# A change to a kernel

A Trainium2 kernel in Tile. Each change is traced through the code before it is run; then its result is given, and at the end why.

## The inputs

From the reference program:

~~~python
D_MODEL = 1024
BATCH = 1
SEQ = 256
DEPTH = 2
D_MIX = D_MODEL
CONV_DIM = D_MIX // 4
CONV_K = 3
MLA_HEADS = 8
MLA_NOPE = 64
MLA_ROPE = 32
MLA_V = 64
MLA_Q_RANK = 384
MLA_KV_RANK = 256
LRU_DIM = D_MIX // 4
LRU_BLOCKS = 4
LRU_BW = LRU_DIM // LRU_BLOCKS
LRU_CONV_K = 4
LRU_C = 8.0
ROPE_THETA = 10000.0
Q_BLOCK = 128
D_FF = 3584
N_EXPERTS = 8
TOP_K = 2
N_DENSE = (DEPTH + 1) // 2
N_MOE = DEPTH // 2
DN_ALPHA = (2.0 * DEPTH) ** 0.25
DN_BETA = (8.0 * DEPTH) ** -0.25
LN_EPS = 1e-5
RMS_EPS = 1e-6
IN_SPLITS = (CONV_DIM, CONV_DIM, CONV_DIM, MLA_Q_RANK, MLA_KV_RANK, MLA_ROPE, LRU_DIM, LRU_DIM)
D_IN = sum(IN_SPLITS)
MIX_SPLITS = (CONV_DIM, MLA_HEADS * MLA_V, LRU_DIM)
kernel_name = "hymba_style_conv_mla_rglru_moe_encoder"
~~~

The reference program's inputs, by name, type and shape:

~~~text
x: float32 [1, 256, 1024]
ln_in_g: float32 [1024]
ln_in_b: float32 [1024]
w_in: float32 [2, 1024, 1952]
conv_w: float32 [2, 3, 256]
q_norm_g: float32 [2, 384]
w_uq: float32 [2, 384, 768]
kv_norm_g: float32 [2, 256]
w_ukv: float32 [2, 256, 1024]
lru_conv_w: float32 [2, 4, 256]
lru_conv_b: float32 [2, 256]
lru_wa: float32 [2, 2, 4, 64, 64]
lru_ba: float32 [2, 2, 256]
lru_wi: float32 [2, 2, 4, 64, 64]
lru_bi: float32 [2, 2, 256]
lru_lam: float32 [2, 2, 256]
mix_norm_g: float32 [2, 1024]
w_out: float32 [2, 1024, 1024]
ln1_g: float32 [2, 1024]
ln1_b: float32 [2, 1024]
dense_w_gate: float32 [1, 1024, 3584]
dense_w_up: float32 [1, 1024, 3584]
dense_w_down: float32 [1, 3584, 1024]
moe_w_router: float32 [1, 1024, 8]
moe_w_gate: float32 [1, 8, 1024, 3584]
moe_w_up: float32 [1, 8, 1024, 3584]
moe_w_down: float32 [1, 8, 3584, 1024]
ln2_g: float32 [2, 1024]
ln2_b: float32 [2, 1024]
~~~

## The kernel

This version passes the check below. Parts that the changes do not touch are left out, as marked.

~~~python
from contextlib import ExitStack
import numpy as np
import concourse.bass as bass
import concourse.tile as tile
from concourse import mybir
from concourse._compat import with_exitstack
from concourse.masks import make_identity
F32 = mybir.dt.float32
F32R = mybir.dt.float32r
I32 = mybir.dt.int32
AF = mybir.ActivationFunctionType
OP = mybir.AluOpType
AX = mybir.AxisListType
P = 128
D = 1024
S = 256
NB = S // P
DC = D // P
HEADS = 8
EXPERTS = 8
FB = 7
ALPHA = 4.0 ** 0.25
LN_EPS = 1e-5
RMS_EPS = 1e-6
# ... lines 25 to 30 stand in the diff
RING = 8
PIECES = 4
class Pair:
    def __init__(self, hi, lo):
        self.hi, self.lo = hi, lo
    def __getitem__(self, key):
        return Pair(self.hi[key], self.lo[key] if self.lo is not None else None)
@with_exitstack
def hybrid_encoder_kernel(ctx, tc, x_in, pp_in, lnr_in, tab_in, wa_in, wm_in, out):
    nc = tc.nc
    V, A, G, T = nc.vector, nc.scalar, nc.gpsimd, nc.tensor
    consts = ctx.enter_context(tc.tile_pool(name="consts", bufs=1))
    ring = ctx.enter_context(tc.tile_pool(name="ring", bufs=RING))
    pieces = ctx.enter_context(tc.tile_pool(name="pieces", bufs=PIECES))
    state = ctx.enter_context(tc.tile_pool(name="state", bufs=1))
    small = ctx.enter_context(tc.tile_pool(name="small", bufs=4))
    psum = ctx.enter_context(tc.tile_pool(name="psum", bufs=8, space=bass.MemoryType.PSUM))
    def mm(dst, lhsT, rhs, start, stop):
        if isinstance(lhsT, Pair):
            terms = [(lhsT.hi, rhs.hi)]
            if rhs.lo is not None:
                terms.append((lhsT.hi, rhs.lo))
            if lhsT.lo is not None:
                terms.append((lhsT.lo, rhs.hi))
        else:
            terms = [(lhsT, rhs)]
        for i, (a, b) in enumerate(terms):
            T.matmul(dst, lhsT=a, rhs=b, start=start and i == 0,
                     stop=stop and i == len(terms) - 1, skip_group_check=True)
    def bank(name):
# ... lines 61 to 67 stand in the diff
            cursor[1] = ring.tile([P, TILE], F32, name="w", tag="w")
# ... lines 69 to 81 stand in the diff
        nc.sync.dma_start(out=t, in_=x_in[b * P:(b + 1) * P, :])
# ... lines 83 to 114 stand in the diff
        V.tensor_scalar_add(ve, mv[:, 1:2], LN_EPS)
# ... lines 116 to 122 stand in the diff
        banks = [bank("xTp") for _ in range(4)]
        for b in range(NB):
            for q in range(4):
                for k in range(2):
                    c = 2 * q + k
                    T.transpose(banks[q][:, k * S + b * P:k * S + (b + 1) * P],
                                xs[b][:, c * P:(c + 1) * P], ident)
        for q in range(4):
            dh = hi[:, 2 * q:2 * q + 2, :].rearrange("p c t -> p (c t)")
            dl = lo[:, 2 * q:2 * q + 2, :].rearrange("p c t -> p (c t)")
            A.copy(dh, banks[q])
            V.tensor_tensor(dl, banks[q], dh.bitcast(F32), op=OP.subtract)
        return Pair(hi, lo)
    cdec = consts.tile([P, 8], F32, name="cdec")
    hbias = consts.tile([P, 2, 8], F32, name="hbias")
    def decay_consts():
        lam = consts.tile([P, 8], F32, name="lam")
        for l in range(2):
            o = l * PP_L
            V.tensor_scalar_mul(hbias[:, l, :], pp[:, o + PP_BA:o + PP_BA + 8], 0.5)
            V.tensor_scalar_mul(lam[:, 4 * l:4 * l + 4], pp[:, o + PP_LAM:o + PP_LAM + 4], -1.0)
        na = consts.tile([P, 8], F32, name="nabs")
        V.tensor_scalar_mul(na, lam, -1.0)
        V.tensor_tensor(na, na, lam, op=OP.min)
        base = consts.tile([P, 1], F32, name="ebase")
        V.memset(base, float(np.e))
        t = consts.tile([P, 8], F32, name="texp")
        G.tensor_tensor(t, base.to_broadcast([P, 8]), na, op=OP.pow)
        s = consts.tile([P, 8], F32, name="sat")
        V.tensor_scalar_add(s, t, 2.0)
        V.reciprocal(s, s)
        V.tensor_tensor(s, s, t, op=OP.mult)
        z = consts.tile([P, 8], F32, name="zat")
        V.tensor_tensor(z, s, s, op=OP.mult)
        acc = consts.tile([P, 8], F32, name="accat")
        V.tensor_scalar_mul(acc, z, 1.0 / 17.0)
        for k in (15, 13, 11, 9, 7, 5, 3):
            V.scalar_tensor_tensor(acc, acc, 1.0 / k, z, op0=OP.add, op1=OP.mult)
        V.scalar_tensor_tensor(acc, acc, 1.0, s, op0=OP.add, op1=OP.mult)
        V.tensor_scalar(lam, lam, 0.0, 2.0, op0=OP.max, op1=OP.mult)
        V.scalar_tensor_tensor(cdec, acc, 4.0, lam, op0=OP.mult, op1=OP.add)
    def rms_scale(sqs, n, name):
        pb = bank("rms_" + name)
        for b in range(NB):
            for i, s in enumerate(sqs):
                T.matmul(pb[:, b * P:(b + 1) * P], lhsT=s[:, b * P:(b + 1) * P], rhs=ones,
                         start=b == 0 and i == 0, stop=i == len(sqs) - 1, skip_group_check=True)
        ve = small.tile([P, NB], F32, name="rve", tag="rve")
        V.tensor_scalar(ve, pb[:, 0:NB * P:P], 1.0 / n, RMS_EPS, op0=OP.mult, op1=OP.add)
        rstd = small.tile([P, NB], F32, name="rrs_" + name, tag="rrs_" + name, bufs=1)
        G.tensor_tensor(rstd, ve, mhalf.to_broadcast([P, NB]), op=OP.pow)
        return rstd
    def bcast_cols(rstd, name):
        pb = bank("bc_" + name)
        for b in range(NB):
            T.matmul(pb[:, b * P:(b + 1) * P], lhsT=rstd[:, b:b + 1].to_broadcast([P, P]), rhs=ident,
                     start=b == 0, stop=True, skip_group_check=True)
        return pb[:, 0:S]
    def mixer(l, xT):
        o = l * PP_L
        def col(i):
            return pp[:, o + i:o + i + 1]
        with tc.tile_pool(name=f"mix{l}", bufs=1) as mx:
            def tmp(name, shape=(P, 512), tag="t", bufs=10):
                return mx.tile(list(shape), F32, name=name, tag=tag, bufs=bufs)
# ... lines 188 to 195 stand in the diff
                pr = half(name)
                A.activation(pr.hi, src, AF.Copy, scale=g)
                V.scalar_tensor_tensor(pr.lo, src, g, pr.hi.bitcast(F32), op0=OP.mult, op1=OP.subtract)
                return pr
            def square(name, src):
# ... lines 201 to 227 stand in the diff
            xc = tmp("xc", tag="xc", bufs=1)
# ... lines 229 to 283 stand in the diff
                    for i in range(2):
                        g0 = ((d * 2 + kind) * 2 + i) * P
                        T.matmul(pg[:, i * S:(i + 1) * S], lhsT=wgate[:, g0:g0 + P], rhs=xc[:, i * S:(i + 1) * S],
                                 start=i == 0, stop=True, skip_group_check=True)
                    t = tmp(f"th{kind}")
                    for i in range(2):
                        A.activation(t[:, i * S:(i + 1) * S], pg[:, i * S:(i + 1) * S], AF.Tanh,
                                     scale=0.5, bias=hbias[:, l, kind * 4 + d * 2 + i:kind * 4 + d * 2 + i + 1])
                    th.append(t)
                s = th[0]
                for i in range(2):
                    c = cdec[:, 4 * l + 2 * d + i:4 * l + 2 * d + i + 1]
# ... lines 296 to 317 stand in the diff
                            V.tensor_tensor_scan(h[:, sl], r[:, sl], u[:, sl], 0.0, op0=OP.mult, op1=OP.add)
# ... lines 319 to 332 stand in the diff
                    V.scalar_tensor_tensor(yi, yi, col(PP_MG + m0 + i), rb, op0=OP.mult, op1=OP.mult)
                    pr = half("yn")
                    A.copy(pr.hi, yi)
# ... lines 336 to 342 stand in the diff
                    T.matmul(ps[:, b * S:(b + 1) * S], lhsT=qs[h][:, b * P:(b + 1) * P], rhs=kt[:, h, :],
# ... lines 344 to 359 stand in the diff
                for j in range(NB):
                    for b in range(NB):
                        T.transpose(pt[:, j * S + b * P:j * S + (b + 1) * P],
                                    pe[:, b * S + j * P:b * S + (j + 1) * P], ident)
                pT = tmp("pT", tag="pT", bufs=2)
                A.copy(pT, pt)
                pTs[h] = pT
            yms, msq, po = [], [], [None]
            def values(h):
                k = h % 2
                if k == 0:
                    po[0] = bank("po")
                pT = pTs.pop(h)
                for j in range(NB):
                    T.matmul(po[0][64 * k:64 * k + 64, 0:S], lhsT=vt[:, j, h * 64:(h + 1) * 64],
                             rhs=pT[:, j * S:(j + 1) * S], start=j == 0, stop=j == NB - 1,
                             skip_group_check=True)
# ... lines 377 to 461 stand in the diff
                    mm(acc[b][k], hs[n][:, b * P:(b + 1) * P], ds[n][:, k * 512:(k + 1) * 512], first, last)
# ... lines 463 to 474 stand in the diff
                hp = fp.tile([P, 2, S], F32R, name="hp", tag="hp", bufs=5)
# ... lines 476 to 492 stand in the diff
            G.iota(iota, pattern=[[1, P]], base=0, channel_multiplier=0, allow_small_or_imprecise_dtypes=True)
            tri = mp.tile([P, P], F32, name="tri", bufs=1)
            G.affine_select(tri, ones, pattern=[[1, P]], base=0, channel_multiplier=-1,
                            compare_op=OP.is_gt, fill=0.0)
            lowm = mp.tile([P, 8, 8], F32, name="lowm", bufs=1)
            G.affine_select(lowm, ones[:, 0:64].rearrange("p (a b) -> p a b", a=8), pattern=[[1, 8], [-1, 8]],
                            base=0, channel_multiplier=0, compare_op=OP.is_gt, fill=0.0)
            xh, xl = [], []
            for b in range(NB):
                h = mp.tile([P, D], F32R, name=f"xh{b}", bufs=1)
                A.copy(h, xs[b])
                lo = mp.tile([P, D], F32R, name=f"xl{b}", bufs=1)
                V.tensor_tensor(lo, xs[b], h.bitcast(F32), op=OP.subtract)
                xh.append(h)
                xl.append(lo)
# ... lines 508 to 511 left out
            V.tensor_tensor(rwl, rw, rwh.bitcast(F32), op=OP.subtract)
            rwp = Pair(rwh, rwl)
            plg = bank("plg")
            for c in range(DC):
                mm(plg[0:EXPERTS, 0:S], rwp[:, c * EXPERTS:(c + 1) * EXPERTS], xT[:, c, :], c == 0, c == DC - 1)
# ... lines 517 to 526 left out
            nm = mp.tile([P, NB], F32, name="rnm", bufs=1)
# ... lines 528 to 530 left out
            for b in range(NB):
# ... lines 532 to 546 left out
                sm = mp.tile([P, 1], F32, name="rsm")
# ... lines 548 to 577 left out
            def gather(pair, shift):
# ... lines 579 to 585 left out
                for q in range(4):
# ... lines 587 to 595 left out
                    pv = pb.rearrange("p (c e s) -> p c e s", c=2, e=2)
# ... lines 597 to 618 left out
            def scatter(ohT, gs, py):
                y = state.tile([P, 2, D], F32R, name="y", tag="xT_hi")
                for k in range(2):
                    sl = slice(k * 512, (k + 1) * 512)
# ... lines 623 to 625 left out
                for b in range(NB):
                    for k in range(2):
                        sl = slice(k * 512, (k + 1) * 512)
# ... lines 629 to 632 left out
            def experts(shift):
# ... lines 634 to 641 left out
                for e in range(EXPERTS):
                    xg = work[e][0]
                    for fb in range(FB):
                        pgu = []
                        hp = None
                        for i in range(2):
                            pb = bank("gu")
                            for q in range(4):
                                w = piece()
                                for k in range(2):
                                    c = 2 * q + k
                                    mm(pb, xg[:, c, :], w[:, k * 512:(k + 1) * 512], c == 0, c == DC - 1)
                            pgu.append(pb)
                            if i == 0 and last is not None:
                                hp = turn(last[0])
                        h = mp.tile([P, 512], F32, name="h", tag="h", bufs=2)
                        A.activation(h, pgu[0], AF.Silu)
                        V.tensor_tensor(h, h, pgu[1], op=OP.mult)
                        if last is not None:
                            finish(hp, *last[1:])
                        if fb == 3 and e % 2 == 1 and e + 1 < EXPERTS:
                            work[e + 1], work[e + 2] = gather((e + 1, e + 2), shift)
                        if fb == 0:
                            py = [bank(f"py{k}") for k in range(2)]
# ... lines 666 to 668 left out
            cnt = nc.values_load(flag[0:1, 0:1], min_val=0, max_val=S,
                                 skip_runtime_bounds_check_because="at most every token is counted")
            with tc.If(cnt > P):
                stream.extend((wm_in, i) for i in range(wm_in.shape[0]))
                experts(P)
            for b in range(NB):
# ... lines 675 to 692 stand in the diff
def _moe_order():
    order, late = [], []
    for e in range(EXPERTS):
        for b in range(FB):
            order += [(e, b, i, q) for i in range(2) for q in range(4)]
# ... lines 698 to 700 left out
def _pack(x, ln_in_g, ln_in_b, w_in, conv_w, q_norm_g, w_uq, kv_norm_g, w_ukv, lru_conv_w, lru_conv_b,
          lru_wa, lru_ba, lru_wi, lru_bi, lru_lam, mix_norm_g, w_out, ln1_g, ln1_b, dense_w_gate,
          dense_w_up, dense_w_down, moe_w_router, moe_w_gate, moe_w_up, moe_w_down, ln2_g, ln2_b):
    f = np.float32
    def cols(v):
        return np.asarray(v).reshape(-1, P).T
# ... lines 707 to 710 left out
    pp.append(np.asarray(moe_w_router)[0].reshape(DC, P, EXPERTS).transpose(1, 0, 2).reshape(P, -1))
    pp = np.concatenate(pp, axis=1)
    lnr = np.stack([ln_in_g, ln_in_b, ln1_g[0], ln1_b[0], ln2_g[0], ln2_b[0],
                    ln1_g[1], ln1_b[1], ln2_g[1], ln2_b[1]])
    pos = np.arange(S, dtype=f)
    inv = (f(10000.0) ** (-np.arange(0, 32, 2, dtype=f) / f(32))).astype(f)
    ang = (pos[:, None] * inv[None, :]).astype(f)
# ... lines 718 to 727 stand in the diff
        n = w.shape[1] // P
        return w.reshape(DC, P, n, P).transpose(2, 1, 0, 3).reshape(n, P, PIECE)
    def moving(w):
        return w.reshape(-1, P, D)
    def tiles(ps):
        a = np.stack(ps)
        return a.reshape(-1, 2, P, PIECE).transpose(0, 2, 1, 3).reshape(-1, P, TILE)
    def pad(a):
        return np.concatenate([a, np.zeros((P, PIECE - a.shape[1]), f)], axis=1)
    def mixer_pieces(l):
        w = np.asarray(w_in[l])
        kr = w[:, 1408:1440]
        z = np.concatenate([w[:, 768:1408], kr, swapped(kr), np.zeros((D, 64), f), w[:, 1696:1952],
                            w[:, 1440:1696], w[:, 0:768]], axis=1)
        z = stationary(z)
        uq = np.asarray(w_uq[l]).reshape(384, HEADS, 96)
        uq = np.concatenate([uq, swapped(uq[..., 64:96])], axis=-1)
        uq = uq.reshape(3, P, 4, 2, P).transpose(2, 1, 3, 0, 4).reshape(4, P, 768)
        ukv = np.asarray(w_ukv[l]).reshape(256, HEADS, 128)
        uk = ukv[..., 0:64].reshape(2, P, 4, P).transpose(1, 2, 0, 3).reshape(P, 1024)
        uv = ukv[..., 64:128].reshape(2, P, 512).transpose(1, 0, 2).reshape(P, 1024)
        gates = np.zeros((P, 2, 2, 2, P), f)
        for d in range(2):
            for k, src in enumerate((lru_wa, lru_wi)):
                for n in range(4):
# ... lines 753 to 760 stand in the diff
    ffn = []
    for n in range(FB * 4):
        ffn += [wg[n], wu[n]] + ([wd[n - 1]] if n else [])
    ffn.append(wd[-1])
    wa = tiles(mixer_pieces(0) + ffn + mixer_pieces(1))
    wm = np.empty((EXPERTS * FB * 12, P, PIECE), f)
    order = _moe_order()
    where = {k: i for i, k in enumerate(order)}
    for i, w in enumerate((moe_w_gate, moe_w_up)):
        w = np.asarray(w)[0].reshape(EXPERTS, 4, 2, P, FB, 512)
        for e in range(EXPERTS):
            for b in range(FB):
                for q in range(4):
                    wm[where[e, b, i, q]].reshape(P, 2, 512)[...] = w[e, q, :, :, b].transpose(1, 0, 2)
    w = np.asarray(moe_w_down)[0].reshape(EXPERTS, FB, 4, P, D)
    for e in range(EXPERTS):
        for b in range(FB):
            for q in range(4):
                wm[where[e, b, 2, q]] = w[e, b, q]
    wm = wm.reshape(-1, 2, P, PIECE).transpose(0, 2, 1, 3).reshape(-1, P, TILE)
    return {"x": np.asarray(x).reshape(S, D), "pp": pp, "lnr": lnr, "tab": tab, "wa": wa,
            "wm": wm}
def kernel(**inputs):
# ... lines 784 to 788 left out
    for name, a in _pack(**{k: np.asarray(v) for k, v in inputs.items()}).items():
        a = np.ascontiguousarray(a)
        arrays[f"in_{name}_dram"] = a
        args.append(nc.dram_tensor(f"in_{name}_dram", a.shape, mybir.dt.from_np(a.dtype), kind="ExternalInput").ap())
    args.append(nc.dram_tensor("out_0_dram", (1, S, D), F32, kind="ExternalOutput").ap()[0])
# ... lines 794 to 797 left out
~~~

## The check

Each version is built for the chip and then run in the instruction-level simulator with its race detector on. The run must end, and the outputs must be finite and agree with the reference within bounds. A version can fail by a data race, a semaphore race, a deadlock, NaN or inf, wrong values, a read of memory that it has not written, or a refusal by the build. The simulator fills memory that was never written with NaN and refuses most reads of bytes that still belong to an earlier tile. Tile gives a tile its slot at its first write; tiles of one tag take their slots in the order in which the code first writes them, while other ready work may be reordered; a deadlock over slots is found when the kernel is built. The race detector takes semaphore waits and drains, with what follows from them, as order. Queue order serves between TensorE's matmuls and transposes, except in the row-tile case below; on another engine it does not order a compute instruction's write after an earlier compute instruction's read, whatever the distance. It also counts as data races, when nothing orders them, two engines on one PSUM bank and 32-partition quadrant, reads included; two matmuls from different row tiles of one tiling mode into one bank and quadrant; and two Pool instructions in which different Q7 cores both read or both write the same 16 partitions, the cores being counted from each operand's start partition. A wait on an engine's compute instruction covers its earlier compute instructions. Most reads of SBUF or PSUM bytes last written under another tensor's name are refused, padding included.

## Change 1, to the kernel above

~~~diff
--- before.py
+++ after.py
@@ -25,6 +25,7 @@
 TILE = 2048
 PIECE = 1024
 PP_CONVW, PP_QG, PP_KVG, PP_LCW, PP_LCB = 0, 6, 9, 11, 19
+MIX_KINDS = [PIECE] * 4 + [0] + [PIECE] * 8 + [768] * 2 + [PIECE] * 2 + [768] + [PIECE] * 2 + [768] + [PIECE] * 10
 PP_BA, PP_BI, PP_LAM, PP_MG, PP_L = 21, 25, 29, 33, 41
 PP_ROUTER = 2 * PP_L
 PP_N = PP_ROUTER + DC * EXPERTS
@@ -61,7 +62,9 @@
         return psum.tile([P, 512], F32, name=name, tag="bank")
     stream = [(wa_in, i) for i in range(wa_in.shape[0])] + [(wm_in, i) for i in range(wm_in.shape[0])]
     cursor = [0, None]
-    def raw_piece():
+    ready = []
+    kinds = MIX_KINDS + [PIECE] * (12 * FB) + MIX_KINDS
+    def load_piece():
         i, k = divmod(cursor[0], TILE // PIECE)
         if k == 0:
             src, j = stream[i]
@@ -69,13 +72,26 @@
             nc.sync.dma_start(out=cursor[1], in_=src[j])
         cursor[0] += 1
         return cursor[1][:, k * PIECE:(k + 1) * PIECE]
-    def piece(n=PIECE):
-        src = raw_piece()[:, :n]
-        hi = pieces.tile([P, PIECE], F32R, name="hi", tag="hi")
-        lo = pieces.tile([P, PIECE], F32R, name="lo", tag="lo")
-        A.copy(hi[:, :n], src)
-        V.tensor_tensor(lo[:, :n], src, hi[:, :n].bitcast(F32), op=OP.subtract)
-        return Pair(hi, lo)
+    def ahead(n, lo_engine=None):
+        while len(ready) < n:
+            kind = kinds[cursor[0]] if cursor[0] < len(kinds) else PIECE
+            src = load_piece()
+            if kind == 0:
+                ready.append(src)
+                continue
+            hi = pieces.tile([P, PIECE], F32R, name="hi", tag="hi")
+            lo = pieces.tile([P, PIECE], F32R, name="lo", tag="lo")
+            A.copy(hi[:, :kind], src[:, :kind])
+            (lo_engine or V).tensor_tensor(lo[:, :kind], src[:, :kind], hi[:, :kind].bitcast(F32), op=OP.subtract)
+            ready.append(Pair(hi, lo))
+    def take(look=PIECES - 1):
+        if not ready:
+            ahead(1)
+        w = ready.pop(0)
+        ahead(look)
+        return w
+    def piece():
+        return take(0)
     xs = []
     for b in range(NB):
         t = state.tile([P, D], F32, name=f"x{b}")
@@ -83,32 +99,33 @@
         xs.append(t)
     lnp = ctx.enter_context(tc.tile_pool(name="lnp", bufs=1))
     rows = {}
-    def load_rows(i):
+    def load_rows(i, eng=nc.gpsimd):
         for j in range(2):
             t = lnp.tile([P, D], F32, name=f"lnrow{j}")
             src = lnr_in[2 * i + j:2 * i + j + 1, :]
-            nc.sync.dma_start(out=t, in_=src.to_broadcast([P, D]))
+            eng.dma_start(out=t, in_=src.to_broadcast([P, D]))
             rows[i, j] = t
-    load_rows(0)
+    load_rows(0, nc.sync)
     pp = consts.tile([P, PP_N], F32, name="pp")
     nc.sync.dma_start(out=pp, in_=pp_in)
-    tab = consts.tile([P, 512], F32, name="tab")
+    tab = consts.tile([P, 2 * S + P], F32, name="tab")
     ident = consts.tile([P, P], F32, name="ident")
     make_identity(nc, ident)
     ones = consts.tile([P, P], F32, name="ones")
     G.memset(ones, 1.0)
     mhalf = consts.tile([P, 1], F32, name="mhalf")
     G.memset(mhalf, -0.5)
-    fold = consts.tile([64, P], F32, name="fold")
-    G.memset(fold, 0.0)
-    for r in range(2):
-        for c in range(2):
-            V.tensor_copy(fold[32 * r:32 * r + 32, 64 + 32 * c:96 + 32 * c],
-                          ident[32 * r:32 * r + 32, 32 * r:32 * r + 32])
-    def layer_norm(b, r, i):
+    def layer_norm(b, r, i, adds=()):
         stats = small.tile([P, 2, 6], F32, name="stats", tag="stats")
         for h in range(2):
-            V.bn_stats(stats[:, h, :], r[:, h * 512:(h + 1) * 512])
+            sl = slice(h * 512, (h + 1) * 512)
+            for src, scale, k in adds:
+                if k == h:
+                    if scale is None:
+                        V.scalar_tensor_tensor(r[:, sl], r[:, sl], ALPHA, src, op0=OP.mult, op1=OP.add)
+                    else:
+                        V.scalar_tensor_tensor(r[:, sl], src, scale, r[:, sl], op0=OP.mult, op1=OP.add)
+            V.bn_stats(stats[:, h, :], r[:, sl])
         mv = small.tile([P, 2], F32, name="mv", tag="mv")
         V.bn_aggr(mv, stats)
         ve = small.tile([P, 1], F32, name="ve", tag="ve")
@@ -116,7 +133,9 @@
         rstd = small.tile([P, 1], F32, name="rstd", tag="rstd")
         G.tensor_tensor(rstd, ve, mhalf, op=OP.pow)
         V.scalar_tensor_tensor(r, r, mv[:, 0:1], rows[i, 0], op0=OP.subtract, op1=OP.mult)
-        V.scalar_tensor_tensor(xs[b], r, rstd, rows[i, 1], op0=OP.mult, op1=OP.add)
+        for h in range(2):
+            sl = slice(h * 512, (h + 1) * 512)
+            V.scalar_tensor_tensor(xs[b][:, sl], r[:, sl], rstd, rows[i, 1][:, sl], op0=OP.mult, op1=OP.add)
     def transpose_x():
         hi = state.tile([P, DC, S], F32R, name="xT_hi", tag="xT_hi")
         lo = state.tile([P, DC, S], F32R, name="xT_lo", tag="xT_lo")
@@ -188,8 +207,13 @@
             def half(name):
                 t = mx.tile([P, 2, S], F32R, name=name, tag="half", bufs=8)
                 return Pair(t[:, 0, :], t[:, 1, :])
+            later = []
+            def tick(n=1):
+                for _ in range(n):
+                    if later:
+                        later.pop(0)()
             def zgroup(dst, m=P, start=True):
-                w = piece(PIECE)
+                w = take()
                 for c in range(DC):
                     mm(dst, w[:, c * P:c * P + m], xT[:, c, :], start and c == 0, c == DC - 1)
             def scaled_pair(name, src, g):
@@ -201,27 +225,6 @@
                 s = tmp(name, (P, S), tag="sq", bufs=5)
                 A.activation(s, src, AF.Square)
                 return s
-            cq, qsq, ckv, kvsq = [], [], [], []
-            for i in range(3):
-                pz = bank("zq")
-                zgroup(pz[:, 0:S])
-                cq.append(scaled_pair(f"cq{i}", pz[:, 0:S], col(PP_QG + i)))
-                qsq.append(square(f"qsq{i}", pz[:, 0:S]))
-            for i in range(2):
-                pz = bank("zkv")
-                zgroup(pz[:, 0:S])
-                ckv.append(scaled_pair(f"ckv{i}", pz[:, 0:S], col(PP_KVG + i)))
-                kvsq.append(square(f"kvsq{i}", pz[:, 0:S]))
-                if i == 0:
-                    rq = rms_scale(qsq, 384, "q")
-            kt = mx.tile([P, HEADS, S], F32, name="kt")
-            pz = bank("zkr")
-            zgroup(pz[0:64, 0:S], m=64)
-            kr = tmp("kr", (64, S), tag="kr", bufs=1)
-            V.tensor_tensor(kr, pz[0:64, 0:S], tab[0:64, S:2 * S], op=OP.mult)
-            rkv = rms_scale(kvsq, 256, "kv")
-            tq = tmp("tq", (P, S), tag="tq", bufs=1)
-            V.tensor_tensor(tq, bcast_cols(rq, "q"), tab[:, 0:S], op=OP.mult)
             lxp = tmp("lxp", (P, 2, S + 3), tag="lxp", bufs=1)
             G.memset(lxp[:, :, 0:1], 0.0)
             G.memset(lxp[:, :, S + 1:S + 3], 0.0)
@@ -229,55 +232,28 @@
             pz = bank("zlx")
             for i in range(2):
                 zgroup(pz[:, i * S:(i + 1) * S], start=i == 0)
-                if i == 0:
-                    pk = bank("krot")
-                    T.matmul(pk[:, 0:S], lhsT=fold, rhs=kr, start=True, stop=True)
-                    krow = pk[64:128, None, 0:S].to_broadcast([64, 4, S])
-                    A.copy(kt[64:128, 0:4, :], krow)
-                    V.tensor_copy(kt[64:128, 4:8, :], krow)
-                    rkb = tmp("rkb", (P, S), tag="rkb", bufs=1)
-                    V.tensor_copy(rkb, bcast_cols(rkv, "kv"))
             A.copy(lxp[:, :, 1:S + 1], pz.rearrange("p (c t) -> p c t", c=2))
+            if l == 0:
+                decay_consts()
             for i in range(2):
                 d = xc[:, i * S:(i + 1) * S]
                 V.tensor_scalar(d, lxp[:, i, 0:S], col(PP_LCW + i), col(PP_LCB + i), op0=OP.mult, op1=OP.add)
                 for j in range(1, 4):
                     V.scalar_tensor_tensor(d, lxp[:, i, j:j + S], col(PP_LCW + 2 * j + i), d,
                                            op0=OP.mult, op1=OP.add)
-            w = piece()
-            for hp in range(4):
-                pk = bank("pk")
-                for c in range(2):
-                    mm(pk[:, 0:S], w[:, (hp * 2 + c) * P:(hp * 2 + c + 1) * P], ckv[c], c == 0, c == 1)
-                for k in range(2):
-                    V.tensor_tensor(kt[0:64, 2 * hp + k, :], pk[64 * k:64 * k + 64, 0:S],
-                                    rkb[64 * k:64 * k + 64, :], op=OP.mult)
-            vt = mx.tile([P, NB, 512], F32, name="vt")
-            w = piece()
-            for b in range(NB):
-                pv = bank("pv")
-                for c in range(2):
-                    mm(pv, ckv[c][:, b * P:(b + 1) * P], w[:, c * 512:(c + 1) * 512], c == 0, c == 1)
-                A.activation(vt[:, b, :], pv, AF.Copy, scale=rkv[:, b:b + 1])
-            wgate = raw_piece()
-            qs, uqw = {}, {}
-            def make_q(h):
-                if h >= HEADS:
-                    return
-                if h % 2 == 0:
-                    uqw[h // 2] = piece(768)
-                w = uqw[h // 2]
-                pq = bank("pq")
-                for c in range(3):
-                    k = (h % 2) * 3 + c
-                    mm(pq[:, 0:S], w[:, k * P:(k + 1) * P], cq[c], c == 0, c == 2)
-                q = tmp("q", (P, S), tag="q", bufs=3)
-                V.tensor_tensor(q, pq[:, 0:S], tq, op=OP.mult)
-                qs[h] = q
-            make_q(0)
-            make_q(1)
+            cq, qsq, ckv, kvsq = [], [], [], []
+            def zq(i):
+                pz = bank("zq")
+                zgroup(pz[:, 0:S])
+                cq.append(scaled_pair(f"cq{i}", pz[:, 0:S], col(PP_QG + i)))
+                qsq.append(square(f"qsq{i}", pz[:, 0:S]))
+            def zkv(i):
+                pz = bank("zkv")
+                zgroup(pz[:, 0:S])
+                ckv.append(scaled_pair(f"ckv{i}", pz[:, 0:S], col(PP_KVG + i)))
+                kvsq.append(square(f"kvsq{i}", pz[:, 0:S]))
             ss, us, rs = [], [], []
-            for d in range(2):
+            def gates(d, wgate):
                 th = []
                 for kind in range(2):
                     pg = bank("pg")
@@ -296,22 +272,23 @@
                     A.activation(s[:, i * S:(i + 1) * S], s[:, i * S:(i + 1) * S], AF.Tanh, scale=c, bias=c)
                 r = tmp("r")
                 G.tensor_scalar(r, s, 1.0, None, op0=OP.add)
+                G.tensor_scalar(s, s, 1e-30, None, op0=OP.max)
                 ss.append(s)
                 us.append(th[1])
                 rs.append(r)
-            def recurrence():
-                hs = []
-                for d in range(2):
-                    V.tensor_scalar_max(ss[d], ss[d], 1e-30)
-                    A.activation(ss[d], ss[d], AF.Sqrt)
-                for d in range(2):
+            hsum = []
+            def queue_recurrence():
+                def inv(d, i):
+                    sl = slice(i * S, (i + 1) * S)
+                    V.reciprocal(rs[d][:, sl], rs[d][:, sl])
+                def gate_input(d):
                     s, u, r = ss[d], us[d], rs[d]
-                    V.reciprocal(r, r)
+                    V.scalar_tensor_tensor(u, u, 1.0, xc, op0=OP.add, op1=OP.mult)
                     G.tensor_tensor(s, s, r, op=OP.mult)
-                    V.scalar_tensor_tensor(u, u, 1.0, xc, op0=OP.add, op1=OP.mult)
                     G.tensor_tensor(u, u, s, op=OP.mult)
                     G.tensor_scalar(r, r, 2.0, -1.0, op0=OP.mult, op1=OP.add)
-                    h = s
+                def scan(d):
+                    u, r, h = us[d], rs[d], ss[d]
                     for i in range(2):
                         sl = slice(i * S, (i + 1) * S)
                         if d == 0:
@@ -319,14 +296,123 @@
                         else:
                             V.tensor_tensor_scan(h[:, sl][:, ::-1], r[:, sl][:, ::-1], u[:, sl][:, ::-1], 0.0,
                                                  op0=OP.mult, op1=OP.add)
-                    hs.append(h)
-                G.tensor_tensor(hs[0], hs[0], hs[1], op=OP.add)
-                return hs[0]
-            def group_norm(y, m0, name):
+                def total():
+                    G.tensor_tensor(ss[0], ss[0], ss[1], op=OP.add)
+                    hsum.append(ss[0])
+                for d in range(2):
+                    for i in range(2):
+                        later.append(lambda d=d, i=i: inv(d, i))
+                    later.append(lambda d=d: gate_input(d))
+                later.append(lambda: None)
+                later.append(lambda: scan(0))
+                later.append(lambda: scan(1))
+                later.append(total)
+            zq(0)
+            zq(1)
+            wgate = take()
+            gates(0, wgate)
+            zq(2)
+            gates(1, wgate)
+            for d in range(2):
+                A.activation(ss[d], ss[d], AF.Sqrt)
+            queue_recurrence()
+            zkv(0)
+            tick()
+            rq = rms_scale(qsq, 384, "q")
+            zkv(1)
+            tick()
+            pz = bank("zkr")
+            zgroup(pz[0:64, 0:S], m=64)
+            kr = tmp("kr", (64, S), tag="kr", bufs=1)
+            V.tensor_tensor(kr, pz[0:64, 0:S], tab[0:64, S:2 * S], op=OP.mult)
+            tq = tmp("tq", (P, S), tag="tq", bufs=1)
+            V.tensor_tensor(tq, bcast_cols(rq, "q"), tab[:, 0:S], op=OP.mult)
+            rkv = rms_scale(kvsq, 256, "kv")
+            tick()
+            vt = mx.tile([P, NB, 512], F32, name="vt")
+            w = take()
+            for b in range(NB):
+                pv = bank("pv")
+                for c in range(2):
+                    mm(pv, ckv[c][:, b * P:(b + 1) * P], w[:, c * 512:(c + 1) * 512], c == 0, c == 1)
+                A.activation(vt[:, b, :], pv, AF.Copy, scale=rkv[:, b:b + 1])
+            rkb = tmp("rkb", (P, S), tag="rkb", bufs=1)
+            V.tensor_copy(rkb, bcast_cols(rkv, "kv"))
+            kt = mx.tile([P, HEADS, S], F32, name="kt")
+            pk = bank("krot")
+            T.matmul(pk[:, 0:S], lhsT=tab[0:64, 2 * S:2 * S + P], rhs=kr, start=True, stop=True)
+            krow = pk[64:128, None, 0:S].to_broadcast([64, 4, S])
+            A.copy(kt[64:128, 0:4, :], krow)
+            A.copy(kt[64:128, 4:8, :], krow)
+            tick()
+            w = take()
+            for hp in range(4):
+                pk = bank("pk")
+                for c in range(2):
+                    mm(pk[:, 0:S], w[:, (hp * 2 + c) * P:(hp * 2 + c + 1) * P], ckv[c], c == 0, c == 1)
+                for k in range(2):
+                    V.tensor_tensor(kt[0:64, 2 * hp + k, :], pk[64 * k:64 * k + 64, 0:S],
+                                    rkb[64 * k:64 * k + 64, :], op=OP.mult)
+            tick()
+            qs = {}
+            def make_q(h0):
+                w = take()
+                for h in (h0, h0 + 1):
+                    pq = bank("pq")
+                    for c in range(3):
+                        k = (h % 2) * 3 + c
+                        mm(pq[:, 0:S], w[:, k * P:(k + 1) * P], cq[c], c == 0, c == 2)
+                    q = tmp("q", (P, S), tag="q", bufs=4)
+                    V.tensor_tensor(q, pq[:, 0:S], tq, op=OP.mult)
+                    qs[h] = q
+            gl = {}
+            zb = [None]
+            def filler(i):
+                if i % 2 == 0:
+                    zb[0] = bank("zf")
+                pz = zb[0]
+                zgroup(pz[:, (i % 2) * S:(i % 2 + 1) * S], start=i % 2 == 0)
+                if i == 1:
+                    gl["cc"] = tmp("cc")
+                    A.copy(gl["cc"], pz)
+                elif i == 3:
+                    up = tmp("up", (P, 2, S + 2), tag="up", bufs=1)
+                    G.memset(up[:, :, 0:1], 0.0)
+                    G.memset(up[:, :, S + 1:S + 2], 0.0)
+                    V.tensor_tensor(up[:, :, 1:S + 1], pz.rearrange("p (c t) -> p c t", c=2),
+                                    gl["cc"].rearrange("p (c t) -> p c t", c=2), op=OP.mult)
+                    yc = gl["yc"] = tmp("yc")
+                    def taps(c):
+                        d = yc[:, c * S:(c + 1) * S]
+                        V.tensor_scalar(d, up[:, c, 0:S], col(PP_CONVW + c), None, op0=OP.mult)
+                        for j in range(1, 3):
+                            V.scalar_tensor_tensor(d, up[:, c, j:j + S], col(PP_CONVW + 2 * j + c), d,
+                                                   op0=OP.mult, op1=OP.add)
+                    later[:0] = [lambda: taps(0), lambda: taps(1)]
+                elif i == 5:
+                    gl["cb"] = tmp("cb")
+                    A.copy(gl["cb"], pz)
+                    G.tensor_tensor(gl["yc"], gl["yc"], gl["cb"], op=OP.mult)
+                    group_square("c", gl["yc"])
+                elif i == 7:
+                    gx2 = tmp("gx2")
+                    A.activation(gx2, pz, AF.Square)
+                    gh = tmp("gh")
+                    A.activation(gh, pz, AF.Copy, scale=0.5)
+                    G.tensor_scalar(gx2, gx2, 0.044715, 1.0, op0=OP.mult, op1=OP.add)
+                    V.tensor_tensor(gx2, pz, gx2, op=OP.mult)
+                    A.activation(gx2, gx2, AF.Tanh, scale=float(np.sqrt(2.0 / np.pi)))
+                    V.scalar_tensor_tensor(gh, gx2, 1.0, gh, op0=OP.add, op1=OP.mult)
+                    G.tensor_tensor(gh, gh, hsum[0], op=OP.mult)
+                    gl["yl"] = gh
+                    group_square("l", gh)
+            gsq = {}
+            def group_square(name, y):
                 sq = tmp("ysq")
                 A.activation(sq, y, AF.Square)
-                rs = rms_scale([sq[:, 0:S], sq[:, S:2 * S]], 256, name)
-                rb = bcast_cols(rs, name)
+                gsq[name] = [sq[:, 0:S], sq[:, S:2 * S]]
+            def group_norm(name, y, rstd, m0):
+                rb = bcast_cols(rstd, name)
                 prs = []
                 for i in range(2):
                     yi = y[:, i * S:(i + 1) * S]
@@ -336,7 +422,7 @@
                     G.tensor_tensor(pr.lo, yi, pr.hi.bitcast(F32), op=OP.subtract)
                     prs.append(pr)
                 return prs
-            probs, pTs = {}, {}
+            probs, pTs, sums = {}, {}, {}
             def scores(h):
                 ps = bank("ps")
                 for b in range(NB):
@@ -344,16 +430,20 @@
                              start=b == 0, stop=True, skip_group_check=True)
                 nm = small.tile([P, NB], F32, name="nm", tag="nm")
                 V.tensor_reduce(nm, ps.rearrange("p (b k) -> p b k", b=NB), axis=AX.X, op=OP.max, negate=True)
+                return ps, nm
+            def softmax(h, ps, nm):
                 pe = tmp("pe", tag="pe", bufs=2)
                 sm = small.tile([P, NB], F32, name="sm", tag="sm")
                 for b in range(NB):
                     A.activation(pe[:, b * S:(b + 1) * S], ps[:, b * S:(b + 1) * S], AF.Exp,
                                  bias=nm[:, b:b + 1], accum_out=sm[:, b:b + 1])
+                probs[h], sums[h] = pe, sm
+            def normalise(h):
+                pe, sm = probs[h], sums[h]
                 V.reciprocal(sm, sm)
                 for b in range(NB):
                     V.tensor_scalar(pe[:, b * S:(b + 1) * S], pe[:, b * S:(b + 1) * S], sm[:, b:b + 1], None,
                                     op0=OP.mult)
-                probs[h] = pe
             def flip(h):
                 pe = probs.pop(h)
                 pt = bank("pt")
@@ -377,85 +467,68 @@
                 if k == 1:
                     yms.append(scaled_pair("ym", po[0][:, 0:S], col(PP_MG + 2 + h // 2)))
                     msq.append(square("msq", po[0][:, 0:S]))
-            gl = {}
-            zb = [None]
-            def filler(i):
-                if i % 2 == 0:
-                    zb[0] = bank("zf")
-                pz = zb[0]
-                zgroup(pz[:, (i % 2) * S:(i % 2 + 1) * S], start=i % 2 == 0)
-                if i == 1:
-                    gx2 = tmp("gx2")
-                    A.activation(gx2, pz, AF.Square)
-                    gh = tmp("gh")
-                    A.activation(gh, pz, AF.Copy, scale=0.5)
-                    G.tensor_scalar(gx2, gx2, 0.044715, 1.0, op0=OP.mult, op1=OP.add)
-                    V.tensor_tensor(gx2, pz, gx2, op=OP.mult)
-                    A.activation(gx2, gx2, AF.Tanh, scale=float(np.sqrt(2.0 / np.pi)))
-                    V.scalar_tensor_tensor(gh, gx2, 1.0, gh, op0=OP.add, op1=OP.mult)
-                    gl["g"] = gh
-                elif i == 3:
-                    gl["cb"] = tmp("cb")
-                    A.copy(gl["cb"], pz)
-                elif i == 5:
-                    gl["cc"] = tmp("cc")
-                    A.copy(gl["cc"], pz)
-                elif i == 7:
-                    up = tmp("up", (P, 2, S + 2), tag="up", bufs=1)
-                    G.memset(up[:, :, 0:1], 0.0)
-                    G.memset(up[:, :, S + 1:S + 2], 0.0)
-                    V.tensor_tensor(up[:, :, 1:S + 1], pz.rearrange("p (c t) -> p c t", c=2),
-                                    gl["cc"].rearrange("p (c t) -> p c t", c=2), op=OP.mult)
-                    yc = tmp("yc")
-                    for c in range(2):
-                        d = yc[:, c * S:(c + 1) * S]
-                        V.tensor_scalar(d, up[:, c, 0:S], col(PP_CONVW + c), None, op0=OP.mult)
-                        for j in range(1, 3):
-                            V.scalar_tensor_tensor(d, up[:, c, j:j + S], col(PP_CONVW + 2 * j + c), d,
-                                                   op0=OP.mult, op1=OP.add)
-                    G.tensor_tensor(yc, yc, gl["cb"], op=OP.mult)
-                    gl["yc"] = yc
-            for i in range(HEADS + 1):
-                if i < HEADS:
-                    scores(i)
-                if i > 0:
-                    flip(i - 1)
-                make_q(i + 2)
-                if i < HEADS:
-                    filler(i)
-                if i > 0:
-                    values(i - 1)
-                if i == 0:
-                    h = recurrence()
-                if i == 2:
-                    G.tensor_tensor(gl["g"], gl["g"], h, op=OP.mult)
-                if i == 6:
-                    yl = group_norm(gl["g"], 6, "l")
-            yc = group_norm(gl["yc"], 0, "c")
-            rm = rms_scale(msq, 512, "m")
-            acc = [[bank(f"acc{b}{h}") for h in range(2)] for b in range(NB)]
-            for i, pr in enumerate(yc + yl):
-                w = piece()
+            filler(0)
+            tick()
+            filler(1)
+            tick()
+            make_q(0)
+            tick()
+            acc = None
+            def project(i, pr):
+                w = take()
                 for b in range(NB):
                     for h in range(2):
                         mm(acc[b][h], pr[:, b * P:(b + 1) * P], w[:, h * 512:(h + 1) * 512], i == 0, i == 3)
+            load_rows(1 + 2 * l)
+            ync = ynl = None
+            for i in range(HEADS + 1):
+                if i < HEADS:
+                    ps, nm = scores(i)
+                if i > 0:
+                    flip(i - 1)
+                if i < HEADS:
+                    softmax(i, ps, nm)
+                if i in (0, 2, 4):
+                    make_q(i + 2)
+                if i == 4:
+                    rc = rms_scale(gsq["c"], 256, "c")
+                if i == 5:
+                    ync = group_norm("c", gl["yc"], rc, 0)
+                if i < 6:
+                    filler(i + 2)
+                elif i < 8:
+                    if i == 6:
+                        acc = [[bank(f"acc{b}{h}") for h in range(2)] for b in range(NB)]
+                    project(i - 6, ync[i - 6])
+                if i < HEADS:
+                    normalise(i)
+                if i == 7:
+                    rl = rms_scale(gsq["l"], 256, "l")
+                tick()
+                if i > 0:
+                    values(i - 1)
+            ynl = group_norm("l", gl["yl"], rl, 6)
+            rm = rms_scale(msq, 512, "m")
+            for i in range(2):
+                project(2 + i, ynl[i])
             for b in range(NB):
                 for h in range(2):
                     sl = slice(h * 512, (h + 1) * 512)
                     V.scalar_tensor_tensor(xs[b][:, sl], xs[b][:, sl], ALPHA, acc[b][h], op0=OP.mult, op1=OP.add)
-            ws = [piece() for _ in range(4)]
+            ws = [take(0) for _ in range(4)]
             for b in range(NB):
+                sts = []
                 for h in range(2):
                     pa = bank(f"accm{b}{h}")
                     for i in range(4):
                         mm(pa, yms[i][:, b * P:(b + 1) * P], ws[i][:, h * 512:(h + 1) * 512], i == 0, i == 3)
-                    sl = slice(h * 512, (h + 1) * 512)
-                    V.scalar_tensor_tensor(xs[b][:, sl], pa, rm[:, b:b + 1], xs[b][:, sl], op0=OP.mult, op1=OP.add)
-                layer_norm(b, xs[b], 1 + 2 * l)
+                    sts.append((pa, rm[:, b:b + 1], h))
+                layer_norm(b, xs[b], 1 + 2 * l, sts)
     def dense(xT):
         with tc.tile_pool(name="ffn", bufs=2) as fp:
             acc = [[bank(f"dacc{b}{h}") for h in range(2)] for b in range(NB)]
             hs, ds = {}, {}
+            load_rows(2)
             def down(n, b):
                 first, last = n == 0, n == FB * 4 - 1
                 for k in range(2):
@@ -463,12 +536,10 @@
             for n in range(FB * 4):
                 pgu = bank("gu")
                 for k in range(2):
-                    w = piece()
+                    w = take()
                     for c in range(DC):
                         mm(pgu[:, k * S:(k + 1) * S], w[:, c * P:(c + 1) * P], xT[:, c, :],
                            k == 0 and c == 0, c == DC - 1)
-                if n > 0:
-                    ds[n - 1] = piece()
                 h = fp.tile([P, S], F32, name="h", tag="h", bufs=3)
                 A.activation(h, pgu[:, 0:S], AF.Silu)
                 V.tensor_tensor(h, h, pgu[:, S:2 * S], op=OP.mult)
@@ -476,17 +547,16 @@
                 A.copy(hp[:, 0, :], h)
                 G.tensor_tensor(hp[:, 1, :], h, hp[:, 0, :].bitcast(F32), op=OP.subtract)
                 hs[n] = Pair(hp[:, 0, :], hp[:, 1, :])
+                if n > 0:
+                    ds[n - 1] = take(PIECES - 1 if n < FB * 4 - 1 else 1)
                 if n > 0 and n < FB * 4 - 1:
                     for b in range(NB):
                         down(n - 1, b)
-            ds[FB * 4 - 1] = piece()
+            ds[FB * 4 - 1] = take(0)
             for b in range(NB):
                 for n in range(FB * 4 - 2, FB * 4):
                     down(n, b)
-                for h in range(2):
-                    sl = slice(h * 512, (h + 1) * 512)
-                    V.scalar_tensor_tensor(xs[b][:, sl], xs[b][:, sl], ALPHA, acc[b][h], op0=OP.mult, op1=OP.add)
-                layer_norm(b, xs[b], 2)
+                layer_norm(b, xs[b], 2, [(acc[b][h], None, h) for h in range(2)])
     def moe(xT):
         with tc.tile_pool(name="moe", bufs=2) as mp:
             iota = mp.tile([P, P], F32, name="iota", bufs=1)
@@ -675,18 +745,18 @@
                 layer_norm(b, xs[b], 4)
                 nc.sync.dma_start(out=out[b * P:(b + 1) * P, :], in_=xs[b])
     nc.sync.dma_start(out=tab, in_=tab_in)
-    decay_consts()
-    for b in range(NB):
-        layer_norm(b, xs[b], 0)
-    xT = transpose_x()
-    load_rows(1)
-    mixer(0, xT)
-    xT = transpose_x()
-    load_rows(2)
-    dense(xT)
-    xT = transpose_x()
-    load_rows(3)
-    mixer(1, xT)
+    with tc.manual_schedule():
+        for b in range(NB):
+            layer_norm(b, xs[b], 0)
+        ahead(PIECES - 1, G)
+        xT = transpose_x()
+        mixer(0, xT)
+        ahead(PIECES - 1, G)
+        xT = transpose_x()
+        dense(xT)
+        ahead(PIECES - 1, G)
+        xT = transpose_x()
+        mixer(1, xT)
     xT = transpose_x()
     load_rows(4)
     moe(xT)
@@ -718,10 +788,13 @@
     cos, sin = np.cos(ang).T, np.sin(ang).T
     rope = np.concatenate([cos, cos, -sin, sin]).astype(f)
     scale = f(96 ** -0.5)
-    tab = np.zeros((P, 2 * S), f)
+    tab = np.zeros((P, 2 * S + P), f)
     tab[0:64, 0:S] = scale
     tab[64:128, 0:S] = rope * scale
-    tab[0:64, S:] = rope
+    tab[0:64, S:2 * S] = rope
+    for r in range(64):
+        tab[r, 2 * S + 64 + r % 32] = 1.0
+        tab[r, 2 * S + 96 + r % 32] = 1.0
     def swapped(a):
         return np.concatenate([a[..., 16:32], a[..., 0:16]], axis=-1)
     def stationary(w):
@@ -753,8 +826,8 @@
                     r = 64 * (n % 2)
                     gates[r:r + 64, d, k, n // 2, r:r + 64] = src[l][d][n]
         wo = moving(np.asarray(w_out[l]))
-        return [z[0], z[1], z[2], z[3], z[4], z[5], z[6], z[7], uk, uv, gates.reshape(P, 1024), pad(uq[0]),
-                pad(uq[1]), z[8], z[9], pad(uq[2]), z[10], z[11], pad(uq[3]), z[12], z[13], z[14], z[15],
+        return [z[6], z[7], z[0], z[1], gates.reshape(P, 1024), z[2], z[3], z[4], z[5], uv, uk, z[12], z[13],
+                pad(uq[0]), pad(uq[1]), z[14], z[15], pad(uq[2]), z[10], z[11], pad(uq[3]), z[8], z[9],
                 wo[0], wo[1], wo[6], wo[7], wo[2], wo[3], wo[4], wo[5]]
     wg, wu = stationary(np.asarray(dense_w_gate)[0]), stationary(np.asarray(dense_w_up)[0])
     wd = moving(np.asarray(dense_w_down)[0])
~~~

### Trace

1. The hunks in order.
   - `MIX_KINDS` gives a width per mixer piece.
   - `raw_piece`/`piece(n)` become `load_piece`, `ahead`, `take`, over tags "w" (8), "hi" and "lo" (4 each).
   - `load_rows` moves to the gpsimd queue. `fold` moves into `tab`, now 640 columns.
   - `layer_norm` takes `adds` and splits its last write.
   - The mixer is reordered: lru first, `gates`, the `later` queue with `tick`, `make_q` in pairs, tag "q" 3 to 4, new filler order, scores/softmax/normalise split, `acc` opened at i=6.
   - `dense` takes `ds` after `hp`.
   - The top level uses `tc.manual_schedule()`.
   - `_pack` changes the order of pieces and adds the fold to `tab`.

2. Do widths match pieces? `MIX_KINDS` has 4+1+8+2+2+1+2+1+10 = 31 entries. The pack list is z6 z7 z0 z1, gates, z2 z3 z4 z5 uv uk z12 z13, uq0 uq1, z14 z15, uq2, z10 z11, uq3, z8 z9 and eight wo. The 0 falls on gates, and 768 falls on positions 13, 14, 17 and 20, the four uq. The feed-forward list holds 28·3 = 84 = 12·FB, so the total is 146, 73 full tiles. Beyond that `kind` is PIECE.

3. Does consumption follow it? zlx takes z6, z7; zq(0), zq(1) take z0, z1; `wgate = take()` takes gates; zq(2) z2; zkv z3, z4; zkr z5; vt uv; pk uk; filler(0), (1) z12, z13; make_q(0) uq0. Loop i=0: uq1, z14. i=1: z15. i=2: uq2, z10. i=3: z11. i=4: uq3, z8. i=5: z9. i=6, 7: wo0, wo1. Then wo6, wo7 and wo2 to wo5. The columns agree: z12/13 is the cc product, z14/15 the gated input, z10/11 cb, z8/9 the gelu branch. A 768 piece is read up to column 5·128+128 = 768, all written.

4. Can four piece slots deadlock, since `ahead(look)` writes before `w` is read? With look 3, one `w` and three ready ones make 4, and the newest needs the previous `w`, whose matmuls are already emitted. The raw piece uses no hi/lo slot. For `ws`, after project(3) ready holds wo2, wo3, wo4; the fourth `take(0)` calls `ahead(1)` and uses wo7's slot, whose readers stand before. Exactly 4 are live.

5. The last trip of dense. At n=27 the two takes leave wd26, wd27, z6. `take(1)` returns wd26 and loads nothing; `ds[27] = take(0)` leaves z6. Three are live during `down`. `ahead(3, G)` then fills the free slot and one of wd26/wd27 after the `down` calls. At n=1 and n=14, ds plus three ready is 4, with wu's readers emitted. After mixer 1 nothing is ready, so the MoE's `piece()` starts at cursor 146, even.

6. Ring: the gates tile is kept by `wgate` until gates(1), while a lookahead of three pieces touches at most two or three more of 8 tiles. No cycle arises.

7. `later` queue: inv, inv, gate_input(0), inv, inv, gate_input(1), None, scan(0), scan(1), total. Ticks: zkv(0), zkv(1), after rkv, after krot, after uk, filler(0), filler(1), make_q(0) reach scan(0). i=0 runs scan(1). filler(3) at i=1 puts taps in front: i=1 taps(0), i=2 taps(1), i=3 total. Does filler(5), before the tick of i=3, read a whole `yc`? Both taps ran at i=1 and i=2. `hsum[0]` exists at filler(7), i=5.

8. Recurrence values: r = s+1 is taken before the clamp of s, then Sqrt, reciprocal, s·r, (u+1)·xc, the product and 2r−1, the old formula. G reads s and then rewrites it; each Q7 core keeps its own 16 partitions, and Tile tracks the write after read. `G.tensor_scalar` works on SBUF only. The scan overwrites s after G has read it.

9. Tags in the mixer. "t": six gate tiles plus cc is 7; u and r die by scan(1), so 10 is enough. "half": cq 3, ckv 2; later cq 3 + yms 1; at the end yms 4 + ynl 2 = 6 of 8. "sq": qsq 3, kvsq 2, of 5. "q": at i=2 q3, q4, q5 are live of 4. "pe": pe(i) is written after flip(i−1). `rrs_*` have one tile per mixer, read before the next.

10. PSUM: at i=6 ps, pt, four acc and po make 7 of 8. At i=7 the rms bank comes when ps and pt have had their last reads emitted. At i=5 zf, po, ps, pt and bc fit. Does a rotating slot block on acc? Slots come from a free pool, and dense holds four acc banks likewise. zf's second half uses no start, as the first matmul cleared the bank's bits; per the Trainium skill's PSUM page such a write overwrites where the bit is clear. po's second start covers only quadrants 2 and 3.

11. Fold: row r has ones at 64+r%32 and 96+r%32, what the identity copies built. `tab[0:64, 512:640]` is written by the host array through the same DMA. kr uses rows 0:64 of columns S:2S, still rope.

12. Norms: `load_rows(1 + 2 * l)` comes after the norm reading the former rows, likewise load_rows(2) in dense. `adds` in the mixer gives pa·rm + r after r was scaled by ALPHA; dense gives ALPHA·r + acc. bn_stats follows the add of its own half. `decay_consts()` precedes the first `gates`.

13. Space in the mixer, bytes per partition: ring 65536, pieces 32768, state 24576, lnp 8192, consts 4544, small 1312. Mixer pool: t 20480, half 16384, sq 5120, kt 8192, vt 4096, q 4096, pe 4096, pT 4096, xc 2048, lxp 2080, up 2080, kr, tq and rkb 3072: 75840. The sum is 212768. The Trainium skill's SBUF page gives 224 − 16 = about 208 KiB, 212992. It fits, with padding to 32 bytes; a tight margin.

14. Operands: `ahead(…, G)` subtracts SBUF from SBUF, the form already used for hp. `A.copy(kt[64:128, 4:8, :], krow)` reads PSUM on ScalarE. The gpsimd row load is a plain DMA without cast.

15. Weighing: no step produced a fault. The riskiest access is the write of the lookahead `hi`/`lo` while `w` is unread; it closes by `ahead(look)` being bounded at `PIECES - 1`. What remains is the space margin and the behaviour of `manual_schedule`, whose lines are not printed. The forecast is that it passes.

Verdict before the run: it passes the check (chance of passing: 84 in 100).

### Result

The version passed the check.

## Why change 1 passed

A near version read memory that it had not written, or went out of bounds:

~~~text
RuntimeError: Attempt to read data for sbuf tensor yc_847 (id: 124) accessed memory that's partially uninitialized
~~~

From that version to this one:

~~~diff
--- before.py
+++ after.py
@@ -389,6 +389,5 @@
                             V.scalar_tensor_tensor(d, up[:, c, j:j + S], col(PP_CONVW + 2 * j + c), d,
                                                    op0=OP.mult, op1=OP.add)
-                    later.append(lambda: taps(0))
-                    later.append(lambda: taps(1))
+                    later[:0] = [lambda: taps(0), lambda: taps(1)]
                 elif i == 5:
                     gl["cb"] = tmp("cb")
~~~

The order of the `later` queue was the easiest place to break. `queue_recurrence` queues ten entries. Eight `tick()` calls before the head loop run through `scan(0)`, and the tick of i=0 runs `scan(1)`, so only `total` is left when `filler(3)` is called at i=1.

`later[:0] = [lambda: taps(0), lambda: taps(1)]` puts the taps first. They run at the ticks of i=1 and i=2 and write both halves of `yc`. `filler(5)` at i=3 then multiplies the whole `yc` by `cb`. `total` runs at the tick of i=3, still before `filler(7)` reads `hsum[0]` at i=5.

The near version appended the taps behind `total`. The ticks gave `total` at i=1, `taps(0)` at i=2 and `taps(1)` at i=3. The tick of i=3 stands after `filler(5)`, so only columns 0 to 255 of `yc` were written when `G.tensor_tensor(gl["yc"], gl["yc"], gl["cb"], op=OP.mult)` was emitted. The message names `yc_847` as "partially uninitialized", which fits that half.

The deciding rule comes from the code and the message: a deferred write exists only once its closure has run, and most reads of unwritten bytes are refused, this `G.tensor_tensor`'s among them.

The trace in hindsight. Step 7 decided it: it counted the ticks, placed the taps at i=1 and i=2 and `total` at i=3, and asked whether `filler(5)` reads a whole `yc`. The recount in step 13 gives 212768 bytes of about 208 KiB, a tight margin. Step 15 names the lookahead `hi`/`lo` write as riskiest, while the near version failed at the `yc` read that step 7 had closed. Step 15 also left two doubts, the space margin and the unprinted behaviour of `manual_schedule`; the pass settles both for this build and simulator run. It settles nothing about a chip, which was not run.

To carry over. Where a change defers writes into a queue drained by ticks, count the ticks up to each direct reader, and check that every deferred writer of the whole tile stands ahead of it, including entries already queued.
